# A change to a kernel

A Trainium2 kernel in Tile. Each change is traced through the code before it is run; then its result is given, and at the end why.

## The inputs

From the reference program:

~~~python
D_MODEL = 1024
BATCH = 1
SEQ = 1024
DEPTH = 1
DEC_BATCH = 8
DEC_SEQ = 4
PAST_LEN = 256
PAGE_SIZE = 128
MIX_W = D_MODEL
ML_W = MIX_W // 2
ML_HEADS = 4
ML_HD = ML_W // ML_HEADS
ML_CHUNK = 64
NSA_W = MIX_W - ML_W
NSA_HEADS = 8
NSA_HD = NSA_W // NSA_HEADS
KV_HEADS = 2
Q_PER_KV = NSA_HEADS // KV_HEADS
KV_W = KV_HEADS * NSA_HD
CMP_BLOCK = 32
CMP_STRIDE = 16
CMP_HIDDEN = 256
SEL_BLOCK = 64
N_SELECT = 16
WINDOW = 512
Q_BLOCK = 128
NUM_BUCKETS = 32
REL_MAX_DIST = 128
D_FF = 4 * D_MODEL
ALPHA = (2 * DEPTH) ** 0.25
BETA = (8 * DEPTH) ** -0.25
LN_EPS = 1e-5
NEG = -1e30
FORCE = 1e9
IN_SIZES = (ML_W, ML_W, ML_W, ML_W, ML_HEADS, ML_HEADS, NSA_W, KV_W, KV_W, KV_W, KV_W, KV_W, KV_W, 3 * NSA_HEADS)
N_IN = sum(IN_SIZES)
kernel_name = 'hymba_mlstm_nsa_deepnorm_step'
~~~

The reference program's inputs, by name, type and shape:

~~~text
x_prompt: float32 [1, 1024, 1024]
x_sample: float32 [8, 4, 1024]
cache_cmp_kv: float32 [1, 20, 128, 2, 2, 64]
cache_slc_kv: float32 [1, 20, 128, 2, 2, 64]
cache_win_kv: float32 [1, 8, 256, 2, 2, 64]
state_mlstm_C: float32 [1, 8, 4, 128, 128]
state_mlstm_n: float32 [1, 8, 4, 128]
state_mlstm_m: float32 [1, 8, 4]
page_table: int32 [8, 2]
c_prompt: float32 [1, 1024]
c_sample: float32 [8, 1024]
w_ada: float32 [1, 1024, 6144]
b_ada: float32 [1, 6144]
w_in: float32 [1, 1024, 3360]
b_gate: float32 [1, 8]
ml_norm_g: float32 [1, 512]
cmp_pe: float32 [1, 2, 32, 64]
cmp_w1: float32 [1, 2, 2048, 256]
cmp_w2: float32 [1, 2, 256, 64]
rel_bias: float32 [32, 8]
w_out: float32 [1, 1024, 1024]
ln_g: float32 [1, 2, 1024]
ln_b: float32 [1, 2, 1024]
w_up: float32 [1, 1024, 4096]
w_down: float32 [1, 4096, 1024]
~~~

## The kernel

This version passes the check below. Parts that the changes do not touch are left out, as marked.

~~~python
import math
from contextlib import ExitStack
import numpy as np
import concourse.bass as bass
import concourse.tile as tile
from concourse import mybir
from concourse.masks import make_identity
F32 = mybir.dt.float32
F32R = mybir.dt.float32r
I32 = mybir.dt.int32
AF = mybir.ActivationFunctionType
ALU = mybir.AluOpType
AX = mybir.AxisListType
PSUM = bass.MemoryType.PSUM
DRAM = bass.MemoryType.DRAM
T = 1056
CH = ((0, 384), (384, 384), (768, 288))
TT = [(i * 128, 128) for i in range(8)] + [(1024, 32)]
BIG = 1e30
ALPHA = 2.0 ** 0.25
EPS = 1e-5
GC = math.sqrt(2.0 / math.pi)
TH, HH = T // 2, T // 4
NF = 4
KT, B22L = 0, True
NE = 2
C_UT, C_WM, C_RC, C_BD, C_DS, C_VM, C_SA, C_SM, C_RP, C_N = 0, 128, 256, 257, 273, 305, 313, 345, 377, 505
def split(nc, hi, lo, src):
    nc.scalar.copy(hi, src)
    nc.vector.tensor_tensor(out=lo, in0=src, in1=hi.bitcast(F32), op=ALU.subtract)
def body(tc, io, dbg=None):
    with ExitStack() as top:
        _body(tc, tc.nc, top, io, dbg or {})
def _body(tc, nc, top, io, dbg):
    PE, ACT, DVE, POOL, SP = nc.tensor, nc.scalar, nc.vector, nc.gpsimd, nc.sync
    def pool(name, stack, bufs=1, space=None, side=None):
        kw = {}
        if space is not None:
            kw["space"] = space
        if side is not None:
            kw["side"] = side
        if space is not DRAM:
            kw["reuse_waits"] = "tile"
        return stack.enter_context(tc.tile_pool(name=name, bufs=bufs, **kw))
    def mk(p, shape, dt, tag, bufs=None, name=None):
        kw = {} if bufs is None else {"bufs": bufs}
        return p.tile(list(shape), dt, tag=tag, name=name or tag, **kw)
# ... lines 48 to 54 left out
    def after_last():
        return tc.issue_after(nc.cur_bb.bb.instructions[-1])
    def wtile(name="w"):
        return mk(psw, [128, 512], F32, "w", bufs=2, name=name)
    def v4(x, t=4):
        return x.rearrange("p (b t) -> p b t", t=t)
    def bc(x, n):
        return x.unsqueeze(2).broadcast_to([x.shape[0], x.shape[1], n])
# ... lines 63 to 73 left out
    def rstd_of(dst, var, eps):
        DVE.tensor_scalar(dst, var, eps, None, op0=ALU.add)
        POOL.tensor_tensor(dst, dst, nhalf[:var.shape[0], :var.shape[1]], op=ALU.pow)
# ... lines 77 to 79 left out
    d_v = mk(dr, [T, 256], F32, "d_v")
# ... lines 81 to 124 left out
    def gelu2(u, x):
        DVE.tensor_tensor(out=u, in0=x, in1=x, op=ALU.mult)
        DVE.tensor_scalar(u, u, 0.044715, 1.0, op0=ALU.mult, op1=ALU.add)
        DVE.tensor_tensor(out=u, in0=u, in1=x, op=ALU.mult)
        ACT.activation(u, u, AF.Tanh, scale=GC)
        DVE.scalar_tensor_tensor(out=x, in0=u, scalar=1.0, in1=x, op0=ALU.add, op1=ALU.mult)
    def cmp_k(pk, hid, n, out):
        for g in range(2):
            r = slice(64 * g, 64 * g + 64)
            for ht in range(2):
                PE.matmul(pk[r, 0:n], lhsT=w2[:, 0, ht, :], rhs=hid[:, ht, g], start=(ht == 0), stop=(ht == 1),
                          tile_position=(0, 64 * g))
            ACT.mul(out(g)[r], pk[r, 0:n], 0.5)
    def cmp_v(pv, hid, n, vc):
        for g in range(2):
            for ht in range(2):
                PE.matmul(pv[0:n, 64 * g:64 * g + 64], lhsT=hid[:, ht, g, :], rhs=w2[:, 1, ht, :],
                          start=(ht == 0), stop=(ht == 1))
        DVE.tensor_scalar(vc[0:n], pv[0:n, 0:128].rearrange("p (g d) -> p g d", g=2), 0.5, None, op0=ALU.mult)
# ... lines 144 to 152 left out
    kv = mk(p0, [128, 2, 2, 8, 130], F32, "kv")
    w1 = {}
    WB, XB = 4, 4
    def load_w1(s, hf):
        w1[s, hf] = mk(p0, [128, 8, 256], F32, "w1", bufs=3, name=f"w1{s}{hf}")
        SP.dma_start(w1[s, hf], io["cmp_w1"][:, s, 8 * hf:8 * hf + 8])
# ... lines 159 to 259 left out
    def weights(src, name, stage=None, tag="wst", bufs=1):
        st = mk(stage or wp, [128, 1024], F32, tag, bufs=bufs, name="wst")
        SP.dma_start(st, src)
        h = mk(wp, [128, 8, 128], F32R, "wh", bufs=2, name=name + "h")
        l = mk(wp, [128, 8, 128], F32R, "wl", bufs=2, name=name + "l")
        split(nc, h, l, st.rearrange("p (k c) -> p k c", k=8))
        return h, l
    tile_order = [14, 15, 16, 17, 18, 19, 12, 13] + [x + h for h in range(4) for x in (20, 4, 0, 8)]
    ahead = {}
    def next_weights(mt):
        i = tile_order.index(mt)
        for x in tile_order[i:i + 2]:
            if x not in ahead:
                ahead[x] = weights(io["w_t"][x], f"wt{x}_")
        return ahead[mt]
    def mm24_steps(ps, w, xh, xl, t0, n):
        for i, (a, b) in enumerate(((w[0], xh), (w[0], xl), (w[1], xh))):
            for k in range(8):
                PE.matmul(ps[:, 0:n], lhsT=a[:, k, :], rhs=b[:, k, t0:t0 + n],
                          start=(i == 0 and k == 0), stop=(i == 2 and k == 7))
                if k % 4 == 3:
                    yield 4 * n / 2400, 0.0
    def mm24(*a):
        for _ in mm24_steps(*a):
            pass
    def proj(mt, evac):
        w = next_weights(mt)
        for c, (t0, n) in enumerate(CH):
            ps = wtile(f"pj{mt}_{c}")
            yield from mm24_steps(ps, w, uh, ul, t0, n)
            evac(ps, c, t0, n)
# ... lines 291 to 295 left out
    def btile(name):
        return mk(psB, [128, 512], F32, "b", bufs=2, name=name)
# ... lines 298 to 368 left out
        def evac(ps, c, t0, n):
            rw = mk(pB, [128, 384], F32, "rw", bufs=3, name=f"rw{mt}_{c}")
            if mt >= 16:
                ACT.mul(rw[:, 0:n], ps[:, 0:n], -0.125)
                SP.dma_start(d_q[:, mt - 16, t0:t0 + n], rw[:, 0:n])
            else:
                ACT.copy(rw[:, 0:n], ps[:, 0:n])
                dst = (d_ck if mt < 14 else d_k)[mt % 2]
                SP.dma_start(dst[:, t0:t0 + n], rw[:, 0:n])
            next(between or iter(()), None)
# ... lines 379 to 421 left out
    KSC = 128.0 ** -0.5
    d_gt1 = d_gt.rearrange("a (h c) t -> a h (c t)", h=4)
    mps = {}
    def mtile(name):
        return mk(mps["p"], [128, 512], F32, "m", bufs=1, name=name)
    def tile_A(tag, name):
        return mk(pm, [128, T], F32, tag, bufs=1, name=name)
    LATP, DEN_TOTAL, FILL = 8.0, 240.0, 22.0
    ada_todo = [(1, 0), (1, 1), (1, 2), (1, 3), (2, 0), (2, 1), (2, 2), (2, 3)]
    pw_ada = {}
    WA, SL = 2, (0, 1)
    def ada_unit():
        if not ada_todo or "p" not in pw_ada:
            return
        G, c0 = ada_todo.pop(0)
        pa = mtile(f"ada{G}{c0}")
        pt = mtile(f"adat{G}{c0}")
        ada_part(G, c0, pw_ada["p"], WA, pm, pa, pt)
    heads_done = [False]
    def mlstm_steps():
        for h in range(4):
# ... lines 443 to 514 left out
            for c0, nn in ((0, 3), (3, 3), (6, 2)):
                pn = mtile(f"pn{h}{c0}")
                for j in range(nn):
                    c = c0 + j
                    PE.matmul(pn[:, 129 * j:129 * j + 129], lhsT=dT[:, c], rhs=vn[:, c], start=True, stop=(c == 0))
                    if c:
                        PE.matmul(pn[:, 129 * j:129 * j + 129], lhsT=qd[:, c], rhs=Cs[:, c - 1], start=False, stop=True)
                pv = pn[:, 0:129 * nn].rearrange("p (c d) -> p c d", d=129)
                dd = dn[:, c0:c0 + nn]
                ACT.activation(dd, pv[:, :, 128], AF.Abs)
                DVE.tensor_tensor(out=dd, in0=dd, in1=gcol[:, 2, 8 * h + c0:8 * h + c0 + nn], op=ALU.max)
                DVE.reciprocal(dd, dd)
                DVE.tensor_tensor(out=hs[:, c0:c0 + nn], in0=pv[:, :, 0:128], in1=bc(dd, 128), op=ALU.mult)
# ... lines 528 to 550 left out
            yield 1.0, 2.5
        heads_done[0] = True
        yield from sample_mlstm()
    def sample_mlstm():
        def big(tag, shape, name):
            n = int(np.prod(shape[1:]))
            t = tile_A(tag, name) if tag in "abc" else mk(pm, [128, 8, 129] if tag in ("vn", "Cs") else [128, 8, 128], F32, tag, bufs=1, name=name)
            flat = t if tag in "abc" else t.rearrange("p a b -> p (a b)")
            return flat[0:shape[0], 0:n].rearrange("p (a b) -> p a b", a=shape[1]) if len(shape) == 3 else flat[0:shape[0], 0:n]
        sp = {}
        def small(shape, name):
            return mk(pm, shape, F32, "s_" + name, bufs=1, name="s_" + name)
# ... lines 563 to 568 left out
        RE = big("dT", [4, 12, 32], "RE")
        R, E = RE[:, 0:8], RE[:, 8:12]
# ... lines 571 to 577 left out
        DVE.tensor_tensor(out=R[:, 3], in0=R[:, 0], in1=R[:, 2], op=ALU.subtract)
        DVE.tensor_tensor_scan(out=R[:, 4], data0=sa, data1=R[:, 3], initial=0.0, op0=ALU.add, op1=ALU.max)
        DVE.tensor_tensor(out=v4(R[:, 4]), in0=v4(R[:, 4]), in1=bc(m0, 4), op=ALU.max)
        DVE.tensor_tensor(out=R[:, 5], in0=R[:, 2], in1=R[:, 4], op=ALU.add)
        DVE.tensor_scalar(R[:, 6], R[:, 4], -1.0, None, op0=ALU.mult)
# ... lines 583 to 590 left out
        for h in range(4):
            PE.matmul(pb[:, 32 * h:32 * h + 32], lhsT=s4[:, h], rhs=E[:, 0], start=True, stop=True)
            PE.matmul(pb[:, 128 + 8 * h:136 + 8 * h], lhsT=s4[:, h], rhs=E[:, 3, 0:8], start=True, stop=True)
        PE.transpose(pb[0:32, 160:164], E[:, 1], ident[0:4, 0:4])
        X = small([4, 4, 32], "X")
        DVE.tensor_tensor(out=X, in0=s4[:, :, 0:32], in1=E[:, 2].unsqueeze(1).broadcast_to([4, 4, 32]), op=ALU.mult)
        PE.matmul(pb[:, 164:165], lhsT=X.rearrange("p h t -> p (h t)"), rhs=ones[0:4, 0:1], start=True, stop=True)
        cw = small([128, 38], "cw")
        DVE.tensor_copy(cw[:, 0:32], pb[:, 128:160])
# ... lines 600 to 605 left out
        QDM = [qdm[:, 0:288], qdm[:, 288:576], qdm[:, 576:864], qx[:, 0:288]]
# ... lines 607 to 611 left out
        for h in range(4):
            PE.matmul(pd[0:32, 32 * h:32 * h + 32], lhsT=s4[:, h, 0:32], rhs=R[:, 6], start=True, stop=False)
            PE.matmul(pd[0:32, 32 * h:32 * h + 32], lhsT=R[:, 3], rhs=s4[:, h, 0:32], start=False, stop=True)
            PE.matmul(pd[0:32, 128 + 32 * h:160 + 32 * h], lhsT=kS[:, h], rhs=qS[:, h], start=True, stop=True)
        WS = small([32, 4, 32], "WS")
        DVE.tensor_tensor(out=WS, in0=pd[0:32, 0:128].rearrange("p (h t) -> p h t", h=4),
# ... lines 618 to 626 left out
        for h in range(4):
            PE.matmul(pn[32 * h:32 * h + 32, 0:129], lhsT=WS[:, h], rhs=vS[:, h], start=False, stop=True,
                      tile_position=(0, 32 * h))
        ACT.activation(dS, pn[:, 128:129], AF.Abs)
        DVE.tensor_tensor(out=dS, in0=dS, in1=emS, op=ALU.max)
        DVE.reciprocal(dS, dS)
        hS = small([128, 128], "hS")
# ... lines 634 to 651 left out
        for h in range(4):
# ... lines 653 to 655 left out
            for b0, nb in ((0, 3), (3, 3), (6, 2)):
                pc = mtile(f"pc{h}{b0}")
                PE.matmul(pc[:, 0:129 * nb], lhsT=kwS[:, h], rhs=vm[:, b0:b0 + nb], start=True, stop=True)
                DVE.tensor_tensor(out=St[h][:, b0:b0 + nb], in0=pc[:, 0:129 * nb].rearrange("p (b d) -> p b d", b=nb),
                                  in1=St[h][:, b0:b0 + nb], op=ALU.add)
            SP.dma_start(io["o_Cs"][h], St[h])
            yield 1.8, 5.5
    dense = mlstm_steps()
    def run_dense(cost):
        while cost > 0:
            cost -= next(dense, (1e9, 0))[0]
    s2 = ExitStack()
    pS = pool("pS", s2, side="right")
    pss_ = pool("pss", s2, space=PSUM)
    def xtile(name):
        return mk(pss_, [128, 512], F32, "x", bufs=1, name=name)
    mps["p"] = pss_
    qr = mk(pS, [128, 4, 32], F32, "qr")
    for g in range(2):
        for e in range(2):
            SP.dma_start(qr[64 * g:64 * g + 64, e::2], d_q[64 * e:64 * e + 64, 2 * g:2 * g + 2, 1024:T])
    kn = mk(pS, [128, 2, 32], F32, "kn")
    SP.dma_start(kn, d_k[:, :, 1024:T].rearrange("j p t -> p j t"))
# ... lines 679 to 685 left out
    vN = mk(pS, [32, 2, 128], F32, "vN")
    SP.dma_start(vN, d_v[1024:T].rearrange("t (j d) -> t j d", j=2))
    QF = mk(pS, [128, 8, 2, 4, 4], F32, "QF")
    DVE.memset(QF, 0.0)
    for g in range(2):
        rw_ = slice(64 * g, 64 * g + 64)
        DVE.tensor_copy(QF[rw_, :, g], qr[rw_].rearrange("p r (b t) -> p b r t", t=4))
    pnb = xtile("pnb")
    PE.matmul(pnb[:, 0:132], lhsT=cst[0:32, C_RP:C_RP + 128], rhs=nb, start=True, stop=True)
    NB = mk(pS, [128, 132], F32, "NB")
    DVE.tensor_copy(NB, pnb[:, 0:132])
# ... lines 697 to 700 left out
    TM = mk(pS, [128, 2, 8, 4], F32, "TM")
    CM = mk(pS, [128, 2, 8, 16], F32, "CM")
# ... lines 703 to 707 left out
    def ttr(out, S, bias, init, acc):
        DVE.tensor_tensor_reduce(out=out, in0=S, in1=bias, scale=1.0, scalar=init,
                                 op0=ALU.add, op1=ALU.min, accum_out=acc)
    for h in range(2):
        S = mk(pss_, [128, 1024], F32, "S", bufs=1, name=f"SS{h}")
        SV = mk(pS, [128, 2, 4, 2, 128], F32, "SV", bufs=2, name=f"SV{h}")
        q2 = QF[:, 4 * h:4 * h + 4].rearrange("p b g r t -> p (b g r t)")
        for j in range(2):
            PE.matmul(S[:, 512 * j + 256:512 * j + 288], lhsT=q2, rhs=kn[:, j], start=True, stop=True)
        PE.matmul(S[:, 288:416], lhsT=q2, rhs=kcS, start=True, stop=True)
        pages = [SP.value_load(pt_sb[0:1, i:i + 1], min_val=0, max_val=19) for i in range(8 * h, 8 * h + 8)]
        for b in range(4):
            kb = mk(pS, [128, 2, 256], F32, "kb", bufs=3, name=f"kb{h}{b}")
            B = 4 * h + b
# ... lines 722 to 727 left out
            for j in range(2):
                PE.matmul(S[32 * b:32 * b + 32, 512 * j:512 * j + 256], lhsT=q2[:, 32 * b:32 * b + 32], rhs=kb[:, j],
                          start=True, stop=True, tile_position=(0, 32 * b))
        P = mk(pS, [128, 704], F32, "PS", bufs=1, name=f"PS{h}")
        mn = mk(pS, [128, 8], F32, "mn", bufs=2, name=f"mnS{h}")
        l = mk(pS, [128, 3], F32, "l", bufs=2, name=f"lS{h}")
        ttr(P[:, 576:704], S[:, 288:416], CM[:, h].rearrange("p b n -> p (b n)"), 3e38, mn[:, 0:1])
        for j in range(2):
            o, p = 512 * j, 288 * j
            DVE.tensor_scalar(P[:, p:p + 128], S[:, o:o + 128], 0.0, None, op0=ALU.add, op1=ALU.min, accum_out=mn[:, 3:4])
            ttr(P[:, p + 128:p + 256], S[:, o + 128:o + 256], NB[:, 0:128], mn[:, 3:4], mn[:, 4:5])
            ttr(P[:, p + 256:p + 288], S[:, o + 256:o + 288], TM[:, h].rearrange("p b n -> p (b n)"), mn[:, 4:5], mn[:, 1 + j:2 + j])
# ... lines 740 to 745 left out
        PT = mk(pS, [128, 7, 128], F32, "PTs", bufs=1, name=f"PTs{h}")
# ... lines 747 to 756 left out
        ov = xtile(f"oS{h}")[:, 0:128]
        PE.matmul(ov, lhsT=PT[:, 4], rhs=vcS.rearrange("p g d -> p (g d)"), start=True, stop=False)
        for j in range(2):
            for x in range(2):
# ... lines 761 to 784 left out
    s3 = ExitStack()
    pat = pool("pat", s3)
    psa = pool("psa", s3, space=PSUM)
    mps["p"] = psa
    pw_ada["p"] = pat
    WMX = mk(pat, [128, 384], F32, "WMX")
    POOL.memset(WMX[:, 128:384], 0.0)
    POOL.tensor_copy(WMX[:, 0:128], wm)
    zer = mk(pat, [128, 1], F32, "zer")
    POOL.memset(zer, 0.0)
    SP.dma_start(io["o_v"], d_v)
    for x, d in ((0, d_ck), (2, d_k)):
        SP.dma_start(io["o_kT"][x:x + 2].rearrange("j p t -> p j t"), d.rearrange("j p t -> p j t"))
    with after_last():
        SP.dma_start(io["o_win"].rearrange("b t c -> t b c"), io["win_raw"][:, 4:256, :].rearrange("b t c -> t b c"))
    def attention_kv(g):
        NT = mk(pat, [128, 4, 256], F32, "NT", bufs=1, name=f"NT{g}")
        SP.dma_start(NT, bass.AP(d_rt.tensor, d_rt.offset + 127 + 4 * g * 128 * 383, [[382, 128], [128 * 383, 4], [1, 256]]))
        CB = mk(pat, [128, 4, 120], F32, "CB", bufs=1, name=f"CB{g}")
        POOL.memset(CB[:, :, 0:47], 0.0)
        POOL.memset(CB[:, :, 63:120], BIG)
        POOL.tensor_copy(CB[:, :, 47:63], NT[:, :, 15:256:16])
        V = mk(pat, [128, 2, 8, 128], F32R, "V", bufs=1, name=f"V{g}")
        K = []
        for j in range(2):
            K.append(mk(pat, [128, 1024], F32R, f"K{j}", bufs=1, name=f"K{g}{j}"))
            vr = mk(pat, [128, 8, 64], F32, "qr", bufs=1, name=f"vr{g}{j}")
            SP.dma_start(vr, d_v[0:1024, 128 * j + 64 * g:128 * j + 64 * g + 64].rearrange("(b p) d -> p b d", p=128))
            split(nc, V[:, j, :, 0:64], V[:, j, :, 64:128], vr)
        for hb in range(2):
            for j in range(2):
                kr = mk(pat, [128, 512], F32, "qr", bufs=1, name=f"kr{g}{j}{hb}")
                for hf in range(2):
                    SP.dma_start(kr[64 * hf:64 * hf + 64], d_k[j, 64 * g:64 * g + 64, 512 * hb:512 * hb + 512])
                kk = K[j][:, 512 * hb:512 * hb + 512]
                ACT.copy(kk, kr)
                DVE.tensor_tensor(out=kk[64:128], in0=kr[64:128], in1=kk[64:128].bitcast(F32), op=ALU.subtract)
        return NT, CB, V, K
    def q_prep(g, qb):
        t0 = 128 * qb
        q0 = mk(pat, [128, 4, 128], F32, "qr", bufs=1, name=f"qr{g}{qb}")
        for hf in range(2):
            for e in range(2):
                SP.dma_start(q0[64 * hf:64 * hf + 64, e::2], d_q[64 * e:64 * e + 64, 2 * g:2 * g + 2, t0:t0 + 128])
        QH = mk(pat, [128, 4, 128], F32R, "QH", bufs=2, name=f"QH{g}{qb}")
        QL = mk(pat, [128, 4, 128], F32R, "QL", bufs=2, name=f"QL{g}{qb}")
        split(nc, QH, QL, q0)
        return QH, QL
    CUT = {640: 384, 768: 512, 896: 512, 1024: 512}
    def score_steps(g, qb, r, kvd, qd):
        NT, CB, V, K = kvd
        QH, QL = qd
        nb, k0w, head = qb + 1, max(0, qb - 4), 4 * g + r
        nsel, nwin = 128 * nb, 128 * (nb - k0w)
        nw = 256 if nb > 1 else 128
        P = mk(pat, [128, 1792], F32, "P", bufs=NP, name=f"P{head}_{qb}")
        POOL.memset(P[:, 1728:1792], 0.0)
        mn = mk(pat, [128, 8], F32, "mn", bufs=4, name=f"mn{head}_{qb}")
        l = mk(pat, [128, 3], F32, "l", bufs=4, name=f"l{head}_{qb}")
        for br in (1, 2):
            j = br - 1
            n, k0, o = (nsel, 0, 0) if br == 1 else (nwin, 128 * k0w, 1024)
            parts = [(0, CUT[n]), (CUT[n], n - CUT[n])] if n in CUT else [(0, n)]
            if br == 2 and n == 512:
                parts = [(0, 256), (256, 256)]
            init = 3e38
            for c0, w in parts:
                last = c0 + w == n
                S = mk(psa, [128, 512], F32, "S", bufs=NS, name=f"S{head}_{qb}_{br}_{c0}")
                for i, Q in enumerate((QH, QL)):
                    PE.matmul(S[:, 0:w], lhsT=Q[:, r], rhs=K[j][:, k0 + c0:k0 + c0 + w], start=(i == 0), stop=(i == 1))
                cost = 2 * w / 2400
                if br == 2 and last:
                    for i, Q in enumerate((QH, QL)):
                        PE.matmul(S[:, w:w + 64], lhsT=Q[:, r], rhs=kcP[:, g], start=(i == 0), stop=(i == 1))
                    cost += 0.2
                far = w - nw if last else w
                if far:
                    z = WMX if (br == 2 and nb >= 5 and c0 == 0) else zer.broadcast_to([128, far])
                    ttr(P[:, o + c0:o + c0 + far], S[:, 0:far], z, init, mn[:, 3 + j:4 + j])
                    init = mn[:, 3 + j:4 + j]
                if last:
                    ttr(P[:, o + n - nw:o + n], S[:, far:w], NT[:, r, 256 - nw:256], init, mn[:, br:br + 1])
                    if br == 2:
                        ttr(P[:, 1664:1728], S[:, w:w + 64], CB[:, r, 56 - 8 * qb:120 - 8 * qb], 3e38, mn[:, 0:1])
                        ACT.activation(P[:, 1664:1728], P[:, 1664:1728], AF.Exp, bias=mn[:, 0:1], scale=-1.0,
                                       accum_out=l[:, 0:1])
                    ACT.activation(P[:, o:o + n], P[:, o:o + n], AF.Exp, bias=mn[:, br:br + 1], scale=-1.0,
                                   accum_out=l[:, br:br + 1])
                    if br == 2:
                        DVE.reciprocal(l, l)
                        for x, (a, b) in ((1, (0, nsel)), (2, (1024, 1024 + nwin)), (0, (1664, 1728))):
                            y = 3 * head + x
                            POOL.tensor_scalar(P[:, a:b], P[:, a:b], l[:, x:x + 1], sg[:, qb, y:y + 1],
                                               op0=ALU.mult, op1=ALU.mult)
                yield cost, P
    def blocks_of(g, qb, kvd):
        V, k0w = kvd[2], max(0, qb - 4)
        b = [(128 * x, V[:, 0, x]) for x in range(qb + 1)]
        b += [(1024 + 128 * x, V[:, 1, k0w + x]) for x in range(qb + 1 - k0w)]
        return b + [(1664, vcP[:, g])]
    def turn(name, Ps, bl):
        pt = mk(psa, [128, 512], F32, "pt", bufs=2, name=f"pt{name}")
        ph, pl = (mk(pat, [128, 512], F32R, f"PT{x}", bufs=3, name=f"PT{x}{name}") for x in "hl")
        n = 256 * len(bl)
        for x, (o, _) in enumerate(bl):
            for e, P in enumerate(Ps):
                PE.transpose(pt[:, 256 * x + 128 * e:256 * x + 128 * e + 128], P[:, o:o + 128], ident)
        split(nc, ph[:, 0:n], pl[:, 0:n], pt[:, 0:n])
        return ph, pl
    NS, NP = 2, 4
    L_S, L_P, L_T = 1.6, LATP, 1.9
    heads = [(g, qb, r) for g in range(2) for qb in range(8) for r in range(4)]
    kv, qd_, acc_o, Pt, pready = {}, {}, {}, {}, {}
    now = [0.0]
    def score_queue():
        for i, (g, qb, r) in enumerate(heads):
            yield "need", i
            if (g, qb) not in qd_:
                if g not in kv:
                    kv[g] = attention_kv(g)
                qd_[g, qb] = q_prep(g, qb)
                yield "wait", 4.0
            for cost, P in score_steps(g, qb, r, kv[g], qd_[g, qb]):
                Pt[i] = P
                yield "cost", cost
            pready[i] = now[0] + L_P
    def pair_queue():
        for i in range(0, 64, 2):
            g, qb, r = heads[i]
            yield "head", i
            yield "head", i + 1
            bl = blocks_of(g, qb, kv[g])
            if r == 0:
                acc_o[g, qb] = mk(psa, [128, 512], F32, "o", bufs=1, name=f"o{g}{qb}")
            op = acc_o[g, qb][:, 128 * r:128 * r + 256]
            groups = [bl[x:x + 2] for x in range(0, len(bl), 2)]
            todo = []
            def products(x0, grp, ps):
                for x, (_, vv) in enumerate(grp):
                    for e in range(2):
                        PE.matmul(op, lhsT=vv, rhs=ps[e][:, 256 * x:256 * x + 256], start=(x0 + x == 0 and e == 0),
                                  stop=(x0 + x == len(bl) - 1 and e == 1))
                return "cost", 0.236 * len(grp)
            for gi, grp in enumerate(groups):
                todo.append((now[0] + 0.22 * len(grp) + L_T, (2 * gi, grp, turn(f"{i}_{gi}", (Pt[i], Pt[i + 1]), grp))))
                yield "cost", 0.22 * len(grp)
                if gi:
                    t, x = todo.pop(0)
                    yield "until", t
                    yield products(*x)
            done_heads[0] = i + 2
            while todo:
                t, x = todo.pop(0)
                yield "until", t
                yield products(*x)
            if r == 2:
                ob = mk(pat, [64, 512], F32, "ob", bufs=1, name=f"ob{g}{qb}")
                ACT.copy(ob, acc_o[g, qb][64:128])
                DVE.tensor_tensor(out=ob, in0=acc_o[g, qb][0:64], in1=ob, op=ALU.add)
                x = 128 * (qb % 3)
                o4 = ob.rearrange("p (r q) -> p r q", r=4)
                for e in range(2):
                    SP.dma_start(d_mix[qb // 3][64 * e:64 * e + 64, 4 + 2 * g:6 + 2 * g, x:x + 128], o4[:, e::2])
                blocks_done[0] = 8 * g + qb + 1
                yield "wait", 1.2
    done_heads, blocks_done = [0], [0]
    class Queue:
        def __init__(self, it):
            self.it, self.at, self.need, self.end = it, 0.0, None, False
            self.pull()
        def pull(self):
            while True:
                x = next(self.it, None)
                if x is None:
                    self.end = True
                    return 0.0
                k, v = x
                if k == "cost":
                    return v
                if k == "wait":
                    self.at = max(self.at, now[0] + v)
                    self.need = None
                    return 0.0
                if k == "until":
                    self.at = max(self.at, v)
                    self.need = None
                    return 0.0
                self.need = (k, v)
                return 0.0
        def ready(self):
            if self.end:
                return 1e9
            if self.need:
                k, v = self.need
                if k == "need":
                    return self.at if v < done_heads[0] + NP else 1e8
                return max(self.at, pready.get(v, 1e8))
            return self.at
    xw = ExitStack()
    wo = {}
    ys = {}
    def gated_add(out, ps, gv, m, x, n, smp):
        np_ = n - 32 if smp else n
        DVE.scalar_tensor_tensor(out=out[:, 0:np_], in0=ps[:, 0:np_], scalar=gv[:, m, 0:1], in1=x[:, 0:np_],
                                 op0=ALU.mult, op1=ALU.add)
        if smp:
            DVE.tensor_tensor(out=v4(out[:, np_:n]), in0=v4(ps[:, np_:n]), in1=bc(gv[:, m, 1:9], 4), op=ALU.mult)
            DVE.tensor_tensor(out=out[:, np_:n], in0=out[:, np_:n], in1=x[:, np_:n], op=ALU.add)
    def wout_steps(c, pmix=None):
        if not wo:
            xs.close()
            wo["p"] = pool("p4a", xw, side="right")
            DVE.tensor_scalar(sc2p, ada[:, 4], 1.0, None, op0=ALU.add)
            DVE.tensor_scalar(g1a, ada[:, 2], 1.0 / ALPHA, None, op0=ALU.mult)
            DVE.tensor_scalar(g2a, ada[:, 5], 1.0 / ALPHA, None, op0=ALU.mult)
        pw = wo["p"]
        t0, n = CH[c]
        mh, ml = (mk(pmix or pw, [128, 8, n], F32R, t, name=f"m{c}{t}") for t in (("T2h", "T2l") if pmix else ("mh", "ml")))
        for k in range(0, 8, 2):
            mr = mk(pw, [128, 2, 384], F32, "mr", bufs=2, name=f"mr{c}{k}")
            SP.dma_start(mr[:, :, 0:n], d_mix[c][:, k:k + 2])
            split(nc, mh[:, k:k + 2, 0:n], ml[:, k:k + 2, 0:n], mr[:, :, 0:n])
        ws = {}
        for m in range(8):
            for x in range(m, min(m + 2, 8)):
                ws[x] = ws.get(x) or weights(io["w_out"][x], f"wo{c}{x}", pw, bufs=2)
            w = ws[m]
            xc = mk(pw, [128, 384], F32, "xc", bufs=2, name=f"xc{c}{m}")
            SP.dma_start(xc[:, 0:n], io["xT"][:, m, t0:t0 + n])
            ps = wtile(f"po{c}{m}")
            yield from mm24_steps(ps, w, mh, ml, 0, n)
            ys[c, m] = mk(pw, [128, 384], F32, "y", bufs=14, name=f"y{c}{m}")
            gated_add(ys[c, m], ps, g1a, m, xc, n, c == 2)
    att_total = 196.0
    att_done = den_done = 0.0
    qs, qp = Queue(score_queue()), Queue(pair_queue())
    dn_at, dn_end = 0.0, False
    s_free = [0.0] * NS
    fill, filled = None, 0
    while not (qs.end and qp.end and dn_end):
        t = now[0]
        rp, rs_a = qp.ready(), max(qs.ready(), s_free[0])
        behind = att_done / att_total <= den_done / DEN_TOTAL + 0.01
        best = min(rp, rs_a)
        if best <= t and (behind or dn_at > t):
            if rp <= t:
                qp.need = None
                c = qp.pull()
            else:
                qs.need = None
                c = qs.pull()
                if c:
                    s_free = s_free[1:] + [now[0] + c + L_S]
            now[0] += c
            att_done += c
        elif dn_at <= t:
            x = next(dense, None)
            if x is None:
                dn_end, dn_at = True, 1e9
                continue
            now[0] += x[0]
            den_done += x[0]
            dn_at = now[0] + x[1]
        else:
            if fill is None and heads_done[0] and filled < 2 and blocks_done[0] >= 11 + 3 * filled:
                fill = wout_steps(filled)
            if fill is not None:
                x = next(fill, None)
                if x is None:
                    fill, filled = None, filled + 1
                    continue
                now[0] += x[0]
            else:
                nxt = min(best, dn_at)
                assert nxt < 1e7
                now[0] = max(t, nxt)
    assert not ada_todo
    if not filled:
        for _ in fill or wout_steps(0):
            pass
        fill = None
    s3.close()
    ml_s.close()
    early.close()
    if "stopC" in dbg:
        xw.close()
        rs_.close()
        return
    EPA = EPS / ALPHA ** 2
    s6 = ExitStack()
    ops = {}
    def operand(pp, name):
        ops[name] = tuple(mk(pp, [128, 4, TH], F32R, name + x) for x in "hl")
# ... lines 1079 to 1087 left out
    def norm_half(pts, st, cols, hf, rows):
        for x in range(4):
            PE.transpose(pts[hf][0:rows, 128 * x:128 * x + 128], cols[4 * hf + x], ident)
        DVE.bn_stats(st[0:rows, 6 * hf:6 * hf + 6], pts[hf][0:rows])
    def norm_stats(st, rows):
        mv, rs = st[0:rows, 12:14], st[0:rows, 14:16]
        DVE.bn_aggr(mv, st[0:rows, 0:12])
        rstd_of(rs[:, 0:1], mv[:, 1:2], EPA)
        DVE.tensor_scalar(rs[:, 1:2], mv[:, 0:1], rs[:, 0:1], -1.0, op0=ALU.mult, op1=ALU.mult)
        return mv[:, 0:1], rs[:, 0:1], rs[:, 1:2]
    def norm_tiles(pp, name):
        return (mk(pp, [128, 1024], F32, "xn", bufs=3, name=f"xn{name}"),
                mk(pp, [128, 16], F32, "lst", bufs=3, name=f"lst{name}"))
    def norm_rows(pp, pts, name, cols, rows):
        xn, st = norm_tiles(pp, name)
        for hf in range(2):
            norm_half(pts, st, cols, hf, rows)
        _, r, nmr = norm_stats(st, rows)
        for hf in range(2):
            ACT.activation(xn[0:rows, 512 * hf:512 * hf + 512], pts[hf][0:rows], AF.Identity, scale=r, bias=nmr)
        return xn
    def ln1(c):
        t0, n = CH[c]
        tts = [(o, min(128, n - o)) for o in range(0, n, 128)]
        xns = []
        for o, rows in tts:
            pts = [mk(ps4, [128, 512], F32, "t", bufs=4, name=f"pn{c}{o}{hf}") for hf in range(2)]
            xns.append(norm_rows(p4, pts, f"a{c}{o}", [ys[c, m][:, o:o + rows] for m in range(8)], rows))
        for f in range(8):
            pt = mk(ps4, [128, 512], F32, "t2", bufs=2, name=f"pb{c}{f}")
# ... lines 1118 to 1122 left out
            u = uraw[:, f, t0:t0 + n]
            np_ = min(n, 1024 - t0)
            DVE.tensor_scalar(u[:, 0:np_], x1[:, 0:np_], sc2p[:, f, 0:1], ada[:, 3, f, 0:1], op0=ALU.mult, op1=ALU.add)
            if np_ < n:
                DVE.tensor_tensor(out=v4(u[:, np_:n]), in0=v4(x1[:, np_:n]), in1=bc(sc2p[:, f, 1:9], 4), op=ALU.mult)
                DVE.tensor_tensor(out=v4(u[:, np_:n]), in0=v4(u[:, np_:n]), in1=bc(ada[:, 3, f, 1:9], 4), op=ALU.add)
            for a, b, name in ((t0, min(t0 + n, TH), "B21" if f >= 4 else "B11"), (max(t0, TH), t0 + n, "B22")):
                if a < b and (a < TH or f >= 4 and c < 2):
                    hi, lo = (x[:, f % 4, a % TH:a % TH + b - a] for x in ops[name])
                    split(nc, hi, lo, uraw[:, f, a:b])
            if f >= 4 and c:
                a, b = ((0, 240), (240, TH))[c - 1]
                t_sum("T3", f - 4, a, b, POOL if c == 1 else DVE)
                t_sum("T2", f - 4, a, b, POOL if c == 1 else DVE)
                if c == 2 and f < 4 + KT:
                    split(nc, ops["T2"][0][:, f - 4], ops["T2"][1][:, f - 4], ublock("T2", f - 4, 0, TH))
    d_r = [mk(dr, [128, 2, T], F32, f"d_r{p}") for p in range(16)]
    d_v1 = [mk(dr, [128, TH], F32, f"d_v1{p}") for p in range(NF)]
    def product(ps, w, name, h):
        for i, (a, b) in enumerate(((0, 0), (0, 1), (1, 0))):
            for k in range(4):
                PE.matmul(ps[:, 0:HH], lhsT=w[a][:, k], rhs=ops[name][b][:, k, HH * h:HH * h + HH],
                          start=(i == 0 and k == 0), stop=(i == 2 and k == 3))
    def up_early(p):
        pw = wo["p"]
# ... lines 1148 to 1161 left out
    def relu2(x):
        DVE.scalar_tensor_tensor(out=x, in0=x, scalar=0.0, in1=x, op0=ALU.max, op1=ALU.mult)
    blk = {"T2": (0, 0), "T3": (0, TH), "T4": (4, 0), "T1": (4, TH), "B22": (4, TH)}
    sum_of = {"T3": ("B22", "T3", ALU.subtract), "T2": ("T3", "T2", ALU.add),
              "T4": ("T4", "T2", ALU.subtract), "T1": ("B22", "T2", ALU.subtract)}
    def ublock(name, k, a, b):
        f, t = blk[name]
        return uraw[:, f + k, t + a:t + b]
    def t_sum(name, k, a, b, eng):
        x, y, op = sum_of[name]
        eng.tensor_tensor(out=ublock(name, k, a, b), in0=ublock(x, k, a, b), in1=ublock(y, k, a, b), op=op)
    TENG = POOL
    ln1(0)
    for _ in fill or wout_steps(1):
        pass
    ln1(1)
    for _ in wout_steps(2, pq):
        pass
    operand(pq, "T2")
# ... lines 1181 to 1199 left out
    def t_split(name, a=0):
        for k in range(KT if name == "T2" else 0, 4):
            split(nc, ops[name][0][:, k, a:], ops[name][1][:, k, a:], ublock(name, k, a, TH))
    ns = [0]
    def slot(name):
        ns[0] += 1
        if ns[0] % 2:
            t = mk(psd, [128, 2, 512], F32, "d", bufs=2, name=name)
            return [t[:, h] for h in range(2)], [(t[:, :, 0:HH], lambda x: x.rearrange("p (h c) -> p h c", h=2))]
        ts = [wtile(f"{name}{h}") if ns[0] % 4 else mk(psd, [128, 512], F32, "t", bufs=2, name=f"{name}{h}") for h in range(2)]
        return ts, [(t[:, 0:HH], lambda x, h=h: x[:, HH * h:HH * h + HH]) for h, t in enumerate(ts)]
    def w_of(p, name, src):
        hl = [mk(pU, [128, 4, 128], F32R, "a" + x, bufs=4, name=f"a{x}{p}{name}") for x in "hl"]
        split(nc, *hl, src)
        return hl
    def multiply(p, name, w, op):
        ps, pieces = slot(f"p{name}{p}")
        for h in range(2):
            product(ps[h], w, op, h)
        return pieces
    def add(out, v, ps):
        for x, of in ps:
            DVE.tensor_tensor(out=of(out), in0=of(v), in1=x, op=ALU.add)
    def combine(p, v, ps, f, half):
        c = mk(pU, [128, TH], F32, "C", bufs=2, name=f"C{p}{f}{half}")
        add(c, v, ps)
        relu2(c)
        SP.dma_start(d_r[p][:, f, TH * half:TH * half + TH], c)
    def first_products(p, ra, v1):
        for x, of in multiply(p, 1, w_of(p, "11", ra[:, 0:4]), "B11"):
            ACT.copy(of(v1), x)
        combine(p, v1, multiply(p, 2, w_of(p, "12", ra[:, 4:8]), "B21"), 0, 0)
    def up_start(p):
        ra = wpre
        if p > NE:
            ra = mk(pU, [128, 8, 128], F32, "aw", bufs=3, name=f"aws{p}")
            SP.dma_start(ra, io["w_up"][2 * p].rearrange("p (k c) -> p k c", k=8))
        v1 = mk(pU, [128, TH], F32, "V1", bufs=2, name=f"V1s{p}")
        first_products(p, ra, v1)
        SP.dma_start(d_v1[p], v1)
# ... lines 1240 to 1244 left out
        def tile_(tag, bufs=1):
            return mk(pU, [128, TH], F32, tag, bufs=bufs, name=f"{tag}{p}")
# ... lines 1247 to 1263 left out
    def t_step(op):
        if op == "T1" and B22L:
            t_split("B22", 240)
        if op not in ("T2", "T3"):
            for k in range(4):
                t_sum(op, k, 0, TH, TENG)
        t_split(op)
# ... lines 1271 to 1283 left out
    def raw(pp, name, src):
        w = src.shape[-1] == 512
        t = mk(pp, [128, 2, 512 if w else TH], F32, "wr" if w else "rr", bufs=4, name=name)
        SP.dma_start(t, src)
        return t
    def group_raw(j):
        out = {}
        for i, k in ((1, 2), (1, 1), (2, 1), (2, 2)):
            f = 4 * j + 2 * (k - 1)
            out["A%d%d" % (i, k)] = raw(praw[j % 2], f"A{i}{k}_{j}",
                                        io["w_down"][f:f + 2].rearrange("f p c -> p f c")[:, :, 512 * (i - 1):512 * i])
            out["B%d%d" % (k, i)] = raw(praw[j % 2], f"B{k}{i}_{j}", d_r[2 * j + k - 1][:, :, TH * (i - 1):TH * i])
        return out
# ... lines 1297 to 1303 left out
    def operands(a, b, tag=None):
        tag = tag or ("T2", "T1", "T3", "T4")[nx[0] % 4]
        nx[0] += tag != "X"
        out = []
        for x, src in (("h", a), ("l", b)):
            t = mk(px if tag == "X" else pq if tag == "T2" else pT, [128, 4, TH], F32R, tag + x, name=f"op{x}{tag}{nx[0]}")
            w = src.shape[-1]
            split(nc, t[:, 0:2, 0:w], t[:, 2:4, 0:w], src)
            out.append(t)
        return out
    P = {}
    for n, tag in enumerate(("B11h", "B11l", "B21h", "B21l", "B22h", "B22l")):
        P[n + 1] = mk(pq, [128, 4, TH], F32, tag, name=f"acc{n}")
    P[7] = mk(pd, [128, 4, TH], F32, "acc7")
# ... lines 1318 to 1335 left out
    def sums(rs, out, a, b, op, eng=DVE):
        for r in rs:
            eng.tensor_tensor(out=r[out], in0=r[a], in1=r[b], op=op)
    def gated(i, k):
        np_ = TH if k == 1 else 1024 - TH
        for m in range(4):
            f = 4 * (i - 1) + m
            x1 = mk(pd, [128, TH], F32, "x1", bufs=3, name=f"x1d{i}{k}{m}")
            SP.dma_start(x1[:, 0:np_], d_x1[:, f, TH * (k - 1):TH * (k - 1) + np_])
            c = Y[i, k][:, m, 0:np_]
            DVE.scalar_tensor_tensor(out=c, in0=c, scalar=g2a[:, f, 0:1], in1=x1[:, 0:np_], op0=ALU.mult, op1=ALU.add)
    Y = {(1, 1): P[2], (2, 1): P[4], (2, 2): P[5], (1, 2): P[3]}
    ADD, SUB = ALU.add, ALU.subtract
    GROUPS = ((0,), (1, 2), (3, 4), (5, 6))
# ... lines 1350 to 1353 left out
        def go(n, a, b):
            down_product(n, js, [(r[a], r[b]) for r in rs])
# ... lines 1356 to 1395 left out
    def ycols(m, t, n):
        k = t // TH
        return Y[1 + m // 4, 1 + k][:, m % 4, t - TH * k:t - TH * k + n]
# ... lines 1399 to 1424 left out
    def banks(name):
        nt[0] += 1
        return [wtile(f"pnf{name}{hf}") if nt[0] % 2 else mk(psd, [128, 512], F32, "t", bufs=2, name=f"pnf{name}{hf}")
                for hf in range(2)]
    def cols(t, rows):
        return [ycols(m, t, rows) for m in range(8)]
    GT, CE, PM = 0, (1, 1), True
    def combos():
        for o, a, b, e in ((6, 6, 5, CE[0]), (5, 7, 5, CE[1]), (3, 6, 3, CE[0])):
            for m in (range(4) if PM else [slice(0, 4)]):
                (POOL if e else DVE).tensor_tensor(out=P[o][:, m], in0=P[a][:, m], in1=P[b][:, m], op=ADD)
# ... lines 1436 to 1442 left out
        tiles = [(t, 128, cols(t, 128), [(0, t, 128)]) for t in (t0, t0 + 128)]
# ... lines 1444 to 1480 left out
def prepare(i):
# ... lines 1482 to 1493 left out
    def kp(m):
        return m.reshape(8, 128, m.shape[1]).transpose(1, 0, 2)
    a["w_a"] = kp(np.concatenate([sv, wv, mi, mf, ng], 1))
    tiles = [mq[:, 128 * h:128 * h + 128] for h in range(4)]
# ... lines 1498 to 1520 left out
    C = i["state_mlstm_C"][0].transpose(1, 2, 0, 3)
# ... lines 1522 to 1557 left out
_OUTS = {
# ... lines 1559 to 1570 left out
    def smp(z):
        return z[1024:].reshape(1, 8, 4, 2, 2, 64)
# ... lines 1573 to 1579 left out
def kernel(**inputs):
# ... lines 1581 to 1584 left out
    for name, a in prepare({k: np.asarray(v) for k, v in inputs.items()}).items():
        arrays[f"in_{name}"] = a
        io[name] = nc.dram_tensor(f"in_{name}", a.shape, mybir.dt.from_np(a.dtype), kind="ExternalInput").ap()
    for name, shape in _OUTS.items():
        io[name] = nc.dram_tensor(name, shape, F32, kind="ExternalOutput").ap()
# ... lines 1590 to 1594 left out
~~~

## The check

Each version is built for the chip and then run in the instruction-level simulator with its race detector on. The run must end, and the outputs must be finite and agree with the reference within bounds. A version can fail by a data race, a semaphore race, a deadlock, NaN or inf, wrong values, a read of memory that it has not written, or a refusal by the build. The simulator fills memory that was never written with NaN and refuses most reads of bytes that still belong to an earlier tile. Tile gives a tile its slot at its first write; tiles of one tag take their slots in the order in which the code first writes them, while other ready work may be reordered; a deadlock over slots is found when the kernel is built.

## Change 1, to the kernel above

~~~diff
--- before.py
+++ after.py
@@ -804,13 +804,7 @@
         POOL.memset(CB[:, :, 0:47], 0.0)
         POOL.memset(CB[:, :, 63:120], BIG)
         POOL.tensor_copy(CB[:, :, 47:63], NT[:, :, 15:256:16])
-        V = mk(pat, [128, 2, 8, 128], F32R, "V", bufs=1, name=f"V{g}")
-        K = []
-        for j in range(2):
-            K.append(mk(pat, [128, 1024], F32R, f"K{j}", bufs=1, name=f"K{g}{j}"))
-            vr = mk(pat, [128, 8, 64], F32, "qr", bufs=1, name=f"vr{g}{j}")
-            SP.dma_start(vr, d_v[0:1024, 128 * j + 64 * g:128 * j + 64 * g + 64].rearrange("(b p) d -> p b d", p=128))
-            split(nc, V[:, j, :, 0:64], V[:, j, :, 64:128], vr)
+        K = [mk(pat, [128, 1024], F32R, f"K{j}", bufs=1, name=f"K{g}{j}") for j in range(2)]
         for hb in range(2):
             for j in range(2):
                 kr = mk(pat, [128, 512], F32, "qr", bufs=1, name=f"kr{g}{j}{hb}")
@@ -819,7 +813,14 @@
                 kk = K[j][:, 512 * hb:512 * hb + 512]
                 ACT.copy(kk, kr)
                 DVE.tensor_tensor(out=kk[64:128], in0=kr[64:128], in1=kk[64:128].bitcast(F32), op=ALU.subtract)
-        return NT, CB, V, K
+        return NT, CB, K
+    def attention_v(g):
+        V = mk(pat, [128, 2, 8, 128], F32R, "V", bufs=1, name=f"V{g}")
+        for j in range(2):
+            vr = mk(pat, [128, 8, 64], F32, "qr", bufs=1, name=f"vr{g}{j}")
+            SP.dma_start(vr, d_v[0:1024, 128 * j + 64 * g:128 * j + 64 * g + 64].rearrange("(b p) d -> p b d", p=128))
+            split(nc, V[:, j, :, 0:64], V[:, j, :, 64:128], vr)
+        return V
     def q_prep(g, qb):
         t0 = 128 * qb
         q0 = mk(pat, [128, 4, 128], F32, "qr", bufs=1, name=f"qr{g}{qb}")
@@ -832,7 +833,7 @@
         return QH, QL
     CUT = {640: 384, 768: 512, 896: 512, 1024: 512}
     def score_steps(g, qb, r, kvd, qd):
-        NT, CB, V, K = kvd
+        NT, CB, K = kvd
         QH, QL = qd
         nb, k0w, head = qb + 1, max(0, qb - 4), 4 * g + r
         nsel, nwin = 128 * nb, 128 * (nb - k0w)
@@ -878,8 +879,8 @@
                             POOL.tensor_scalar(P[:, a:b], P[:, a:b], l[:, x:x + 1], sg[:, qb, y:y + 1],
                                                op0=ALU.mult, op1=ALU.mult)
                 yield cost, P
-    def blocks_of(g, qb, kvd):
-        V, k0w = kvd[2], max(0, qb - 4)
+    def blocks_of(g, qb, V):
+        k0w = max(0, qb - 4)
         b = [(128 * x, V[:, 0, x]) for x in range(qb + 1)]
         b += [(1024 + 128 * x, V[:, 1, k0w + x]) for x in range(qb + 1 - k0w)]
         return b + [(1664, vcP[:, g])]
@@ -895,7 +896,7 @@
     NS, NP = 2, 4
     L_S, L_P, L_T = 1.6, LATP, 1.9
     heads = [(g, qb, r) for g in range(2) for qb in range(8) for r in range(4)]
-    kv, qd_, acc_o, Pt, pready = {}, {}, {}, {}, {}
+    kv, vs, qd_, acc_o, Pt, pready = {}, {}, {}, {}, {}, {}
     now = [0.0]
     def score_queue():
         for i, (g, qb, r) in enumerate(heads):
@@ -914,7 +915,9 @@
             g, qb, r = heads[i]
             yield "head", i
             yield "head", i + 1
-            bl = blocks_of(g, qb, kv[g])
+            if g not in vs:
+                vs[g] = attention_v(g)
+            bl = blocks_of(g, qb, vs[g])
             if r == 0:
                 acc_o[g, qb] = mk(psa, [128, 512], F32, "o", bufs=1, name=f"o{g}{qb}")
             op = acc_o[g, qb][:, 128 * r:128 * r + 256]
@@ -947,6 +950,8 @@
                 for e in range(2):
                     SP.dma_start(d_mix[qb // 3][64 * e:64 * e + 64, 4 + 2 * g:6 + 2 * g, x:x + 128], o4[:, e::2])
                 blocks_done[0] = 8 * g + qb + 1
+                if qb == 7 and g == 0:
+                    vs[1] = attention_v(1)
                 yield "wait", 1.2
     done_heads, blocks_done = [0], [0]
     class Queue:
@@ -1016,49 +1021,50 @@
             yield from mm24_steps(ps, w, mh, ml, 0, n)
             ys[c, m] = mk(pw, [128, 384], F32, "y", bufs=14, name=f"y{c}{m}")
             gated_add(ys[c, m], ps, g1a, m, xc, n, c == 2)
-    att_total = 196.0
+    att_total = 204.0
     att_done = den_done = 0.0
     qs, qp = Queue(score_queue()), Queue(pair_queue())
     dn_at, dn_end = 0.0, False
     s_free = [0.0] * NS
     fill, filled = None, 0
-    while not (qs.end and qp.end and dn_end):
-        t = now[0]
-        rp, rs_a = qp.ready(), max(qs.ready(), s_free[0])
-        behind = att_done / att_total <= den_done / DEN_TOTAL + 0.01
-        best = min(rp, rs_a)
-        if best <= t and (behind or dn_at > t):
-            if rp <= t:
-                qp.need = None
-                c = qp.pull()
-            else:
-                qs.need = None
-                c = qs.pull()
-                if c:
-                    s_free = s_free[1:] + [now[0] + c + L_S]
-            now[0] += c
-            att_done += c
-        elif dn_at <= t:
-            x = next(dense, None)
-            if x is None:
-                dn_end, dn_at = True, 1e9
-                continue
-            now[0] += x[0]
-            den_done += x[0]
-            dn_at = now[0] + x[1]
-        else:
-            if fill is None and heads_done[0] and filled < 2 and blocks_done[0] >= 11 + 3 * filled:
-                fill = wout_steps(filled)
-            if fill is not None:
-                x = next(fill, None)
+    with tc.manual_schedule(engines={mybir.EngineType.PE}):
+        while not (qs.end and qp.end and dn_end):
+            t = now[0]
+            rp, rs_a = qp.ready(), max(qs.ready(), s_free[0])
+            behind = att_done / att_total <= den_done / DEN_TOTAL + 0.01
+            best = min(rp, rs_a)
+            if best <= t and (behind or dn_at > t):
+                if rp <= t:
+                    qp.need = None
+                    c = qp.pull()
+                else:
+                    qs.need = None
+                    c = qs.pull()
+                    if c:
+                        s_free = s_free[1:] + [now[0] + c + L_S]
+                now[0] += c
+                att_done += c
+            elif dn_at <= t:
+                x = next(dense, None)
                 if x is None:
-                    fill, filled = None, filled + 1
+                    dn_end, dn_at = True, 1e9
                     continue
                 now[0] += x[0]
+                den_done += x[0]
+                dn_at = now[0] + x[1]
             else:
-                nxt = min(best, dn_at)
-                assert nxt < 1e7
-                now[0] = max(t, nxt)
+                if fill is None and heads_done[0] and filled < 2 and blocks_done[0] >= 11 + 3 * filled:
+                    fill = wout_steps(filled)
+                if fill is not None:
+                    x = next(fill, None)
+                    if x is None:
+                        fill, filled = None, filled + 1
+                        continue
+                    now[0] += x[0]
+                else:
+                    nxt = min(best, dn_at)
+                    assert nxt < 1e7
+                    now[0] = max(t, nxt)
     assert not ada_todo
     if not filled:
         for _ in fill or wout_steps(0):
~~~

### Trace

1. The diff, hunk by hunk.
 - `attention_kv` loses `V` and `vr`, and returns `NT, CB, K`.
 - New `attention_v(g)`: tag `V` (bufs=1) and tag `qr` (bufs=1), reading `d_v`.
 - `score_steps` unpacks three values. `blocks_of` takes `V` directly.
 - New dict `vs`.
 - `pair_queue` calls `attention_v(g)` on first need, and `attention_v(1)` after the last pair of g=0.
 - `att_total` goes from 196 to 204.
 - The driver loop is wrapped in `tc.manual_schedule(engines={mybir.EngineType.PE})`. Its statements are otherwise only re-indented.

2. Names and arity. `return NT, CB, K` meets `NT, CB, K = kvd` in `score_steps`. `blocks_of(g, qb, vs[g])` indexes `V[:, 0, x]` and `V[:, 1, k0w + x]` on a tile of shape [128, 2, 8, 128], as before. The largest index is x=7 at qb=7, and k0w + x reaches 3+4=7. No printed code still uses `kvd[2]`. `vs` is a new local of `_body`; the printed code has `vS`, which is a different name.

3. Who writes V before it is read? At i=0 the pair queue passes `yield "head", 0` and `yield "head", 1`. It then runs `if g not in vs`, and `attention_v(0)` issues the DMA into `vr` and `split(...)` into columns 0:64 and 64:128 for j=0 and 1. That covers all 128 columns of all eight blocks. The products follow in the code, so the dependency tracker sees write before read. At i=32, `vs[1]` already exists, written at the end of i=30. All V bytes are written.

4. What does fixing the PE order change? If PE must run in traced order, a slot hazard turns into a deadlock whenever a new tile of a tag is needed by PE while every slot of that tag is held by an older tile that has PE accesses traced later. The rotating tags below are therefore tested against that condition.

5. Tag `V`, one slot. The score queue reaches i=32 when `v < done_heads[0] + NP`, so when done_heads is at least 29. It becomes 30 during the pair i=28, before the products of that pair's last group and all of pair 30. In the old position V for g=1 would be traced there, ahead of PE reads of V0. In the new position `attention_v(1)` stands under `if r == 2:` with `qb == 7 and g == 0`. That is after `while todo:` has yielded every product of i=30. Every V0 reader is traced earlier, so the wait points backward.

6. Tags `K0`, `K1`, `NT`, `CB`, one slot each. `attention_kv(1)` runs at i=32 of the score queue, which is sequential. Heads 0 to 31 have traced all their matmuls on K and all their reads of NT and CB. No pair code reads them. The pointers run backward here too.

7. Tag `qr`, one slot, now interleaved between two queues. Each user (`kr`, `vr`, `q0`) issues its DMA and its ACT/DVE readers with no `yield` in between. The order for g=1 is kr tiles, q0, perhaps more q0, then vr for j=0 and 1. The V1 split waits for the V0 products, which are traced before it. A q0 traced later waits for that vr, and so for old PE work only. Could an earlier q0 wait on something later? Its split writes `QH`/`QL` (bufs=2), whose older tile was read by scores of an earlier qb, all traced. No cycle forms.

8. Tag `P`, NP=4. Head i takes the slot of head i-4. The gate `v < done_heads[0] + NP` gives i-4 < done_heads. `done_heads[0] = i + 2` is set only after every `turn` of the pair is traced, and `turn` holds the PE transposes that read P. First trip: heads 0 to 3 pass with done_heads=0. Head 4 needs done_heads of at least 1, reached at 2. Last: head 63 needs at least 60. `mn` and `l` with 4 buffers are read only inside `score_steps`.

9. `PTh`/`PTl`, 3 buffers. At group gi the list holds gi-1, then gi is turned, then gi-1 is multiplied. Live tiles reach two. Turn gi reuses the slot of gi-3, whose products were traced at trip gi-2. After the loop `while todo` drains the list before the next pair. The `until` yields hand over to other queues, but those touch no PT tile.

10. PSUM tags. `S`, 2 buffers: the matmuls of a part and its `ttr` reads are traced before the yield. `pt`, 2 buffers: the split follows the transposes at once. `o`, 1 buffer: the new accumulator is made at r=0, after the previous one was read into `ob` at r=2. No PE access to an old tile trails the next one's first write.

11. The fill. `wtile`, 2 buffers, is held by one `po` tile across its six yields and evacuated by `gated_add` before the next m. `wh`/`wl`, 2 buffers: at m the tile m+1 takes the slot of m-1, whose 24 matmuls are traced. `mh`/`ml` for c=1 follow all c=0 matmuls.

12. `y`, 14 buffers: could c=0 and c=1 together exceed it? The 15th is c=1, m=6. Its `gated_add` would wait for reads in `ln1(0)`. That holds w slots, but the PE order puts only matmuls 6 and 7 there, and both fit the two w slots. `ln1` transposes use other tags. c=1 starts only at `blocks_done[0] >= 14`, late in the loop. The fill's DRAM reads are gated by 11 and 14 blocks, which cover qb 2 and qb 5 of g=1.

13. `att_total` of 204 only alters `behind`, which picks between the attention queues and dense. Every gate from steps 5 to 12 is a count rather than a model time, so the choice cannot break them. `assert nxt < 1e7` needs some finite ready time. At stalls on `need` the pair queue holds two ready heads, so it moves.

14. The dense side uses tag `m`, one slot. In the printed parts `pn` and `pc` are filled and read within their loop trip. `ada_unit` passes `pa` and `pt` of that one tag to `ada_part`. The bodies of `ada_part` and parts of `mlstm_steps` and `sample_mlstm` are left out, so whether a PE write to one `m` tile trails another's first write cannot be read. The printed `pn` group, with `start=False` at the WS matmul, shows no other mtile between.

15. Data on PE. The Trainium skill page on PSUM says matmuls start and complete in program order, so a pinned order leaves accumulation groups correct. The two pairs sharing `o` each open with `start=True`, which clears bits and not data. The r=0 pair has all its products traced before r=2 begins, so that is harmless. Other cross-engine waits come from Tile's tracking. SBUF tags and sizes in `pat` are unchanged, so space does not grow.

16. Weighing. The riskiest new access is the V1 write into V0's only slot under a fixed PE order. The placement after `while todo:` under `qb == 7 and g == 0` closes it. What stays open is the unseen `m`-tile code and the builder's treatment of the manual region. Nothing printed leads to a fault, so the forecast is a pass, with deadlock as the main alternative.

Verdict before the run: it passes the check (chance of passing: 78 in 100).

### Result

The version passed the check. It also gave the right result on a Trainium2 chip.

## Why change 1 passed

A near version deadlocked:

~~~text
DeadlockException: Deadlock detected!
Tile vr11_5747 (needed by I-5748, InstDMACopy from kernel.py::812) is waiting for a slot of tag 'qr' of pool 'pat' (bufs=1); all of that tag's slots are held by vr10_5742.
Tile V1_5740 (needed by I-5744, InstTensorCopy from kernel.py::29) is waiting for a slot of tag 'V' of pool 'pat' (bufs=1); all of that tag's slots are held by V0_2561.
Tile vn3_6963 (needed by I-6964, InstMemset from kernel.py::446) is waiting for a slot of tag 'vn' of pool 'ml' (bufs=1); all of that tag's slots are held by vn2_5435.
[cut]
~~~

From that version to this one (the hunks that bear on the fault; 4 others are left out):

~~~diff
--- before.py
+++ after.py
@@ -805,11 +805,5 @@
         POOL.memset(CB[:, :, 63:120], BIG)
         POOL.tensor_copy(CB[:, :, 47:63], NT[:, :, 15:256:16])
-        V = mk(pat, [128, 2, 8, 128], F32R, "V", bufs=1, name=f"V{g}")
-        K = []
-        for j in range(2):
-            K.append(mk(pat, [128, 1024], F32R, f"K{j}", bufs=1, name=f"K{g}{j}"))
-            vr = mk(pat, [128, 8, 64], F32, "qr", bufs=1, name=f"vr{g}{j}")
-            SP.dma_start(vr, d_v[0:1024, 128 * j + 64 * g:128 * j + 64 * g + 64].rearrange("(b p) d -> p b d", p=128))
-            split(nc, V[:, j, :, 0:64], V[:, j, :, 64:128], vr)
+        K = [mk(pat, [128, 1024], F32R, f"K{j}", bufs=1, name=f"K{g}{j}") for j in range(2)]
         for hb in range(2):
             for j in range(2):
@@ -820,5 +814,12 @@
                 ACT.copy(kk, kr)
                 DVE.tensor_tensor(out=kk[64:128], in0=kr[64:128], in1=kk[64:128].bitcast(F32), op=ALU.subtract)
-        return NT, CB, V, K
+        return NT, CB, K
+    def attention_v(g):
+        V = mk(pat, [128, 2, 8, 128], F32R, "V", bufs=1, name=f"V{g}")
+        for j in range(2):
+            vr = mk(pat, [128, 8, 64], F32, "qr", bufs=1, name=f"vr{g}{j}")
+            SP.dma_start(vr, d_v[0:1024, 128 * j + 64 * g:128 * j + 64 * g + 64].rearrange("(b p) d -> p b d", p=128))
+            split(nc, V[:, j, :, 0:64], V[:, j, :, 64:128], vr)
+        return V
     def q_prep(g, qb):
         t0 = 128 * qb
@@ -915,5 +916,7 @@
             yield "head", i
             yield "head", i + 1
-            bl = blocks_of(g, qb, kv[g])
+            if g not in vs:
+                vs[g] = attention_v(g)
+            bl = blocks_of(g, qb, vs[g])
             if r == 0:
                 acc_o[g, qb] = mk(psa, [128, 512], F32, "o", bufs=1, name=f"o{g}{qb}")
@@ -948,4 +951,6 @@
                     SP.dma_start(d_mix[qb // 3][64 * e:64 * e + 64, 4 + 2 * g:6 + 2 * g, x:x + 128], o4[:, e::2])
                 blocks_done[0] = 8 * g + qb + 1
+                if qb == 7 and g == 0:
+                    vs[1] = attention_v(1)
                 yield "wait", 1.2
     done_heads, blocks_done = [0], [0]
~~~

The weak point is the only slot of tag `V` (`bufs=1`) once `tc.manual_schedule(engines={mybir.EngineType.PE})` fixes PE to traced order. `V0` is free only after the products of pair 30. `if qb == 7 and g == 0: vs[1] = attention_v(1)` stands after those products, so every reader of `V0` is traced before `V1` is written.

The near version likely has the same manual region, since no printed hunk between the two touches it (four hunks are left out), but it builds V inside `attention_kv(1)`. That runs at head 32, admitted once `done_heads[0]` is 30, before the last-group products of pair 28 and all of pair 30. The message gives two links: `V1` waits for `V0`, and `vr11` waits for `vr10`, whose split writes `V1`. The rest is read from the code and is likely. The `kr` tiles queue behind `vr11` on tag `qr`, the score matmuls of head 32 need K from them, and those matmuls precede the V0 products on PE. The `vn3` line is likely a dense head stuck behind the same PE order.

The rule comes from the message and the code: an early PE instruction must not need a slot that only later PE work frees. In the kernel before the change V stood in the same place, but the manual region was absent, so the V0 products could likely go ahead of the blocked scores.

The trace in hindsight. Step 5 decided it, with the right counts: at least 29, reached as 30 at i=28. Step 7 covers the `qr` link but does not say that it carries the block from `V1` to K.

Step 7 is false in "perhaps more q0, then vr". Head 36, the next to call `q_prep`, needs `done_heads[0]` of at least 33, first met as 34 in pair 32, after `attention_v(1)`. At most one q0 of g=1, that of head 32, comes before that vr.

Step 14 rests on left-out lines. Its "shows no other mtile between" cannot be read, since the lines from the `WS` product to the `pn` matmuls are cut. The result settles its doubt about tag `m` and the doubt about the builder's manual region for this version.

To carry over. When PE is pinned to traced order, check for each one-slot tag that all PE readers of the old tile are traced before any PE instruction that depends on the new tile, including dependence through a shared staging tag such as `qr`.
